# A change to a kernel

A Trainium2 kernel in raw Bass. Each change is traced through the code before it is run; then its result is given, and at the end why.

## The inputs

From the reference program:

~~~python
D_MODEL = 1024
BATCH = 1
SEQ = 256
DEPTH = 2
N_MIXERS = 3
N_ATTN_LAYERS = len(range(0, DEPTH, N_MIXERS))
N_CONV_LAYERS = len(range(1, DEPTH, N_MIXERS))
N_SGU_LAYERS = len(range(2, DEPTH, N_MIXERS))
ATTN_HEADS = 8
ATTN_HEAD_DIM = D_MODEL // (2 * ATTN_HEADS)
Q_BLOCK = 128
REL_BUCKETS = 32
REL_MAX_DIST = 128
CONV_WIDTH = 3
SGU_CHUNK = 128
SGU_GROUPS = 8
SGU_GROUP_DIM = D_MODEL // SGU_GROUPS
PEER_HEADS = 8
PEER_NKEYS = 128
PEER_EXPERTS = PEER_NKEYS * PEER_NKEYS
PEER_KEY_DIM = 256
PEER_HALF = PEER_KEY_DIM // 2
PEER_TOPK = 16
PEER_TOKEN_BLOCK = 128
EPS = 1e-6
kernel_name = "hybrid_diffattn_shortconv_gmlp_peer"
F32 = jnp.float32
_drawn_inputs = setup_inputs
def setup_inputs(seed: int = 0) -> dict:
    key = jax.random.key(seed)
    ks = iter(jax.random.split(key, 32))
    D = D_MODEL
    NA, NC, NS = N_ATTN_LAYERS, N_CONV_LAYERS, N_SGU_LAYERS
    DH = ATTN_HEAD_DIM
    def nrm(shape, scale):
        return jax.random.normal(next(ks), shape, F32) * scale
    return {
        "x": nrm((BATCH, SEQ, D), 1.0),
        "rel_bias": nrm((REL_BUCKETS, ATTN_HEADS), 0.5),
        "norm_mix": 1.0 + nrm((DEPTH, D), 0.02),
        "norm_ffn": 1.0 + nrm((DEPTH, D), 0.02),
        "attn_w_qkv": nrm((NA, D, 3 * D), D ** -0.5),
        "attn_q_gain": 1.0 + nrm((NA, DH), 0.02),
        "attn_k_gain": 1.0 + nrm((NA, DH), 0.02),
        "attn_lam_q1": nrm((NA, DH), 0.1),
        "attn_lam_k1": nrm((NA, DH), 0.1),
        "attn_lam_q2": nrm((NA, DH), 0.1),
        "attn_lam_k2": nrm((NA, DH), 0.1),
        "attn_sub_gain": 1.0 + nrm((NA, 2 * DH), 0.02),
        "attn_w_o": nrm((NA, D, D), D ** -0.5),
        "conv_w_in": nrm((NC, D, 3 * D), D ** -0.5),
        "conv_w": nrm((NC, CONV_WIDTH, D), CONV_WIDTH ** -0.5),
        "conv_w_out": nrm((NC, D, D), D ** -0.5),
        "sgu_w_in": nrm((NS, D, 2 * D), D ** -0.5),
        "sgu_v_gain": 1.0 + nrm((NS, D), 0.02),
        "sgu_w_s": nrm((NS, SGU_GROUPS, SGU_CHUNK, SGU_CHUNK), SGU_CHUNK ** -0.5),
        "sgu_b_s": 1.0 + nrm((NS, SGU_GROUPS, SGU_CHUNK), 0.02),
        "sgu_w_out": nrm((NS, D, D), D ** -0.5),
        "peer_w_q": nrm((DEPTH, D, PEER_HEADS * PEER_KEY_DIM), D ** -0.5),
        "peer_keys": nrm((DEPTH, PEER_HEADS, 2, PEER_NKEYS, PEER_HALF), PEER_HALF ** -0.5),
        "peer_u": nrm((DEPTH, PEER_EXPERTS, D), D ** -0.5),
        "peer_v": nrm((DEPTH, PEER_EXPERTS, D), 0.25),
    }
def setup_inputs(seed=0):
    import zlib
    import numpy as np
    out = dict(_drawn_inputs(seed))
    spreads = {}
    factors = {'attn_lam_q2': 2.799, 'attn_lam_k2': 5.201, 'attn_lam_k1': 2.87}
    for name, (base, spread) in spreads.items():
        noise = np.random.default_rng([zlib.crc32(name.encode()), seed]).standard_normal(out[name].shape)
        drawn = base * np.exp(spread * noise) if base else spread * noise
        out[name] = __import__('jax').numpy.asarray(drawn.astype(out[name].dtype))
    for name, factor in factors.items():
        out[name] = (out[name] * factor).astype(out[name].dtype)
    return out
~~~

## The kernel

This version passes the check below. Parts that the changes do not touch are left out, as marked.

~~~python
import math
from contextlib import ExitStack
import numpy as np
import concourse.bass as bass
from concourse import mybir
F32 = mybir.dt.float32
U32 = mybir.dt.uint32
I32 = mybir.dt.int32
ALU = mybir.AluOpType
ACT = mybir.ActivationFunctionType
AX = mybir.AxisListType
P = 128
D = 1024
SEQ = 256
DEPTH = 2
KT = D // P
HEADS = 8
DH = 64
BUCKETS = 32
MAX_DIST = 128
PH = 8
TOPK = 16
# ... lines 23 to 41 stand in the diff
    j = np.arange(FAR + 1)
    dist = 255 - j
    n = np.maximum(dist, 0)
# ... lines 45 to 47 left out
    row = np.where(n < exact, n, np.minimum(large, BUCKETS - 1))
    row = np.where(dist < 0, BUCKETS, row)
    return (np.arange(BUCKETS + 1)[:, None] == row[None, :]).astype(np.float32)
def uses(n):
    layer, block = divmod(n, 2)
# ... lines 53 to 55 left out
    if layer == 0:
        tt = of(n, "q0", "q1", "k0", "k1")
# ... lines 58 to 61 left out
        pp = of(n, "pv0", "pv1")
    else:
        tt = of(n, "x0", "x1", "z0", "z1", "g0", "g1") + of(n, *(f"keys{c}" for c in range(4) if block == 0))
        pp = of(n, *(f"in{c}" for c in range(6)))
    if n == 0:
        tt = of(0, "x0", "x1", "convw", "bias") + of(1, "x0", "x1") + of(0, "spread0", "spread1", "spread2", "spread3") + tt
        pp = (of(0, "in0", "in1", "in2", "in3") + of(1, "in0", "in1") + of(0, "in4", "in5", "pv0") + of(1, "in2")
# ... lines 69 to 77 left out
def weight_loads():
    first = [("in", 0), ("in", 1), ("in", 2), ("in", 3), ("in", 4), ("in", 5), ("out", 0), ("out", 1), ("keys", 0),
             ("wq", 0), ("wq", 3), ("wq", 1), ("wq", 2)]
    loads = [(0, *what, place) for what, place in zip(first, (0, 1, 2, 3, 0, 1, 2, 3, 0, 2, 3, 1, 0))]
# ... lines 82 to 99 stand in the diff
        self.number = {key: i for i, key in enumerate(order)}
    def bank(self, *key):
# ... lines 102 to 104 left out
    def written_sem(self, *key):
        return self.written[self.number[key] % 2]
# ... lines 107 to 113 stand in the diff
        def psum(name):
            return ctx.enter_context(nc.psum_tensor(name, [P, 512], F32))
        def sem(name):
            return ctx.enter_context(nc.semaphore(name))
        bias_dram = nc.dram_tensor("bias_by_distance", (HEADS, FAR + 1), F32, kind="Internal").ap()
        h = sb("h", [P, 2, D])
# ... lines 120 to 152 stand in the diff
        top_f = sb("top_f", [P, 2 * PH, TOPK])
        best = sb("best", [P, PH, TOPK])
        best_e = sb("best_e", [P, 2, TOPK])
        best_s = sb("best_s", [P, 2])
        pos = sb("pos", [P, 2 * TOPK], U32)
        pos2 = sb("pos2", [P, 2, 2, TOPK], U32)
        pos_f = sb("pos_f", [P, 2, 2, TOPK])
# ... lines 160 to 166 stand in the diff
        stat = sb("stat", [P, 32])
        root = sb("root", [P, 32])
# ... lines 169 to 175 stand in the diff
        subg = sb("subg", [P, P])
# ... lines 177 to 191 stand in the diff
            order = [use for n in range(WINDOWS) for use in uses(n)[k]]
            pools[name] = Pool([psum(f"{name}0"), psum(f"{name}1")], [sem(f"{name}_written{i}") for i in range(2)],
                               [sem(f"{name}_read{i}") for i in range(2)], order)
# ... lines 195 to 210 stand in the diff
        qk_ready = sem("qk_ready")
        logit_max = sem("logit_max")
# ... lines 213 to 218 left out
        idx_ready = sem("idx_ready")
        best_ready = sem("best_ready")
# ... lines 221 to 234 stand in the diff
        acc_read = sem("acc_read")
        h_done = sem("h_done")
        out_done = sem("out_done")
        dve_step = sem("dve_step")
# ... lines 239 to 258 stand in the diff
        def by_row(place):
            return place.rearrange("p (k n) -> p k n", k=KT)
# ... lines 261 to 267 left out
        def written(eng, pool, *key):
            eng.wait_ge(pool.written_sem(*key), pool.times(*key) + 1)
        block = ctx.enter_context(nc.Block())
        @block.sync
        def _(sp):
            def load(n, what, c):
                place, landed, _ = weights(n, what, c)
                if what == "keys":
                    dst = place[:, 0:2 * PH * P].rearrange("p (k d) -> p k d", d=P)
                    src = peer_keys[n // 2].rearrange("h s k d -> k (h s) d")
                else:
                    matrix = {"in": in_dram[n // 2], "out": out_w_dram[n // 2], "wq": peer_w_q[n // 2]}[what]
# ... lines 280 to 293 stand in the diff
                    else:
                        written(sp, pp, 1 if m == 0 and was == "in" else m, f"{was}{at}")
                last[place] = n, what, c
                load(n, what, c)
            for b in range(2):
                sp.wait_ge(h_done, b + 1)
                sp.dma_start(out_dram[b], h[:, b, :]).then_inc(out_done, 16)
            sp.wait_ge(out_done, 32)
        @block.gpsimd
        def _(pool):
            nc.gpsimd.memset(ident[:, :], 0.0).then_inc(pool_step, 1)
            pool.wait_ge(pool_step, 1)
            nc.gpsimd.affine_select(out=ident[:, :], in_=ident[:, :], compare_op=ALU.not_equal, fill=1.0, base=0,
                                    pattern=[[-1, P]], channel_multiplier=1).then_inc(ident_made, 1)
            nc.gpsimd.memset(reverse[:, :], 0.0).then_inc(pool_step, 1)
            pool.wait_ge(pool_step, 2)
# ... lines 310 to 350 stand in the diff
                return pool.bank(*key)
            def project(n, what, c, src):
                place, landed, count = weights(n, what, c)
                pe.wait_ge(landed, count)
                use = f"{what}{c}"
# ... lines 356 to 362 stand in the diff
                    t = nc.tensor.transpose(bank[:, j * P:(j + 1) * P], tile, ident[:, :])
                t.then_inc(tt.written_sem(n, use), 1)
            def tiles(src, first):
                return [src[:, (first + j) * P:(first + j + 1) * P] for j in range(4)]
            def logits(n, pair):
                nk = (n + 1) * P
                for m in range(2):
                    use = f"logits{pair}{m}"
                    bank = take(ss, n, use)
                    for i in range(2):
                        mm = nc.tensor.matmul(bank[:, i * SEQ:i * SEQ + nk], qTa[m * DH:(m + 1) * DH, 2 * pair + i, :],
                                              kTh[m * DH:(m + 1) * DH, 2 * pair + i, 0:nk], start=True, stop=True)
                    mm.then_inc(ss.written_sem(n, use), 1)
# ... lines 376 to 379 left out
            def mix_values(n, c):
                copied(pe, tt, *((n, f"attn{c}{kb}") for kb in range(n + 1)))
                copied(pe, pp, *((m, f"in{k}") for m in range(n + 1) for k in (4, 5)))
                bank = take(pp, n, f"pv{c}")
                for i in range(4):
                    head = 4 * c + i
                    for kb in range(n + 1):
                        mm = nc.tensor.matmul(bank[:, i * P:(i + 1) * P], aT[:, kb, i, :],
                                              vrows[:, kb, head * P:(head + 1) * P], start=(kb == 0), stop=(kb == n))
                mm.then_inc(pp.written_sem(n, f"pv{c}"), 1)
            def turn_input(n, src):
                pe.wait_ge(xn_ready, mixer_input(n))
# ... lines 392 to 394 left out
            def turn_keys(n, chunks):
                place, landed, count = weights(n, "keys", 0)
                pe.wait_ge(landed, count)
                for c in chunks:
                    transpose4(n, f"keys{c}", tiles(place, 4 * c))
            def start():
                pe.wait_ge(small_in, SMALL * 16)
                nc.tensor.transpose(take(tt, 0, "convw")[:, 0:24], cw_rows[:, :], ident[0:24, 0:24]).then_inc(
                    tt.written_sem(0, "convw"), 1)
                pe.wait_ge(dve_step, 1)
                nc.tensor.matmul(take(tt, 0, "bias")[0:HEADS, 0:FAR + 1], rel[:, :], hot, start=True, stop=True).then_inc(
                    tt.written_sem(0, "bias"), 1)
            def side(n, q):
                layer, b = divmod(n, 2)
# ... lines 409 to 418 left out
                if q == 7 and n == 0:
                    pe.wait_ge(bias_in, 16)
# ... lines 421 to 427 stand in the diff
                        project(1, "in", c, x1T)
                if mix_q == 8 and layer == 0:
# ... lines 430 to 469 left out
                if q == min(PROJECT_AT[n]):
                    pe.wait_ge(xn_ready, expert_input(n))
# ... lines 472 to 474 left out
                if q in SCORE_AT[n]:
# ... lines 476 to 479 left out
                    bank = take(ss, n, f"score{c}")
                    for j in range(4):
                        mm = nc.tensor.matmul(bank[:, j * P:(j + 1) * P], qT[:, j, :], keysT[:, 4 * c + j, :], start=True, stop=True)
                    mm.then_inc(ss.written_sem(n, f"score{c}"), 1)
                if q in PROJECT_AT[n]:
                    if n == 0 and q == 23:
                        turn_keys(n, range(1, 4))
# ... lines 487 to 518 stand in the diff
                act.wait_ge(lam_sum, 2)
                nc.scalar.activation(lam_s[:, :], lam_s[:, :], ACT.Exp).then_inc(lam_exp, 1)
                act.wait_ge(consts_made, 4)
# ... lines 522 to 528 stand in the diff
                turn_at = 2 if n == 0 else 1
                def copy(pool, use, dst, scale=1.0, of=n):
# ... lines 531 to 534 left out
                    nc.scalar.activation(dst, src, ACT.Copy, scale=scale).then_inc(pool.read_sem(of, use), 1)
# ... lines 536 to 538 left out
                if q == turn_at and n != 1:
                    for c in range(2):
# ... lines 541 to 546 stand in the diff
                    for c in range(2):
                        copy(tt, f"x{c}", x1T[:, 4 * c:4 * c + 4, :], of=1)
# ... lines 549 to 598 left out
                if q in RANKED_AT[n]:
                    c = RANKED_AT[n][q]
                    act.wait_ge(best_ready, 4 * n + c + 1)
                    nc.scalar.activation(best_e[:, :, :], best_e[:, :, :], ACT.Exp).then_inc(best_exp, 1)
                if q in PROJECT_AT[n]:
                    c = PROJECT_AT[n][q]
                    if n == 0 and q == 23:
                        copy_keys(range(1, 4))
# ... lines 607 to 620 stand in the diff
                     (subg[:, :], sub_gain[0:1, :].partition_broadcast(P))]
            small += [(lam4[:, i, :], v[0:1, :].partition_broadcast(P)) for i, v in enumerate((lam_q1, lam_k1, lam_q2, lam_k2))]
            for i, gain in enumerate((q_gain, k_gain)):
                for m in range(2):
                    small.append((qg[m * DH:(m + 1) * DH, i:i + 1], gain[0:1, :].rearrange("a d -> d a")))
# ... lines 626 to 649 stand in the diff
            def link(ins):
                done[0] += 1
                ins.then_inc(dve_step, 1)
                dve.wait_ge(dve_step, done[0])
            def rms(src3, count, dim):
# ... lines 655 to 666 left out
                for _ in range(3):
                    if count == 1:
                        link(nc.vector.scalar_tensor_tensor(out=t, in0=v, scalar=y, in1=y, op0=ALU.mult, op1=ALU.mult))
                    else:
# ... lines 671 to 679 stand in the diff
                b = window % 2
                dve.wait_ge(v_used, SLOTS * (window + 1))
                for half in range(2):
                    hh = h[:, b, half * 512:(half + 1) * 512]
                    link(nc.vector.tensor_tensor(hh, hh, acc[half][:, :], ALU.add))
                dve.sem_inc(acc_read, 1)
                if window >= WINDOWS - 2:
                    dve.sem_inc(h_done, 1)
            def norm_queries(n):
# ... lines 689 to 692 left out
                dve.sem_inc(qk_ready, 1)
            def add_bias(n, pair):
                nk = (n + 1) * P
                first_key = SEQ - nk
                for m in range(2):
# ... lines 698 to 700 left out
                    at = 4 * (pair % 2) + m
                    link(nc.vector.tensor_tensor(ex[:, at:at + 3:2, 0:nk], src,
                                                 bias[:, 2 * pair:2 * pair + 2, first_key:first_key + nk], ALU.add))
                    dve.sem_inc(ss.read_sem(*key), 1)
            def negative_max(n):
                link(nc.vector.tensor_reduce(mx[:, :], ex[:, :, 0:(n + 1) * P], AX.X, ALU.max))
                link(nc.vector.tensor_scalar(mx[:, :], mx[:, :], -1.0, None, ALU.mult))
                dve.sem_inc(logit_max, 1)
            def difference(n, c):
# ... lines 710 to 721 left out
                dve.sem_inc(attn_ready, 1)
            def convolve(b):
# ... lines 724 to 732 left out
                dve.sem_inc(yT_ready, 1)
            def top16(values, tops, indices):
# ... lines 735 to 746 left out
                for v, t, i in zip(values, tops, indices):
                    last = nc.vector.max_index(i[:, 8:16], t[:, 8:16], v)
                link(last)
            def best_keys(n, c):
# ... lines 751 to 753 left out
                dve.sem_inc(score_used, 1)
# ... lines 755 to 761 left out
            def find_rows(n, c):
                layer = n // 2
                place = pos[:, :].rearrange("p (j k) -> p j k", j=2)
# ... lines 765 to 771 left out
                link(nc.vector.tensor_tensor(by_half, by_half, top_f[:, 4 * c:4 * c + 4, :].unsqueeze(2).to_broadcast([P, 4, TOPK, TOPK]),
                                             ALU.mult))
                link(nc.vector.tensor_reduce(row_f[:, :, :, :].rearrange("p j s k -> p (j s k)"), pick[:, :, :], AX.X, ALU.add))
                index = idx_f[:, :].rearrange("p (j k) -> p j k", j=2)
                link(nc.vector.scalar_tensor_tensor(out=index, in0=row_f[:, :, 0, :], scalar=float(NKEYS), in1=row_f[:, :, 1, :],
                                                    op0=ALU.mult, op1=ALU.add))
                at = n * SLOTS + c * 2 * TOPK
                link(nc.vector.tensor_scalar(idx[:, at:at + 2 * TOPK], idx_f[:, :], float(layer * EXPERTS), None, ALU.add))
                dve.sem_inc(idx_ready, 1)
            def gate(n, c):
                pair = best[:, 2 * c:2 * c + 2, :]
                link(nc.vector.tensor_tensor(best_e[:, :, :], pair, pair[:, :, 0:1].to_broadcast([P, 2, TOPK]), ALU.subtract))
                dve.sem_inc(best_ready, 1)
                dve.wait_ge(best_exp, 4 * n + c + 1)
                link(nc.vector.tensor_reduce(best_s[:, :], best_e[:, :, :], AX.X, ALU.add))
                link(nc.vector.reciprocal(best_s[:, :], best_s[:, :]))
                at = n * SLOTS + c * 2 * TOPK
                g3 = gates[:, at:at + 2 * TOPK].rearrange("p (h k) -> p h k", h=2)
                link(nc.vector.tensor_tensor(g3, best_e[:, :, :], best_s[:, :].unsqueeze(2).to_broadcast([P, 2, TOPK]), ALU.mult))
            def start():
                dve.wait_ge(consts_made, 1)
                dve.wait_ge(small_in, SMALL * 16)
                link(nc.vector.tensor_copy(iota_f[:, :], iota_i[:, :]))
                dve.sem_inc(consts_made, 1)
                link(nc.vector.tensor_scalar(qg[:, 0:1], qg[:, 0:1], DH ** -0.5, None, ALU.mult))
                dve.sem_inc(consts_made, 1)
                link(nc.vector.tensor_scalar(subg[:, :], subg[:, :], 1.0 - LAM_INIT, None, ALU.mult))
                for i in range(2):
                    pair = lam4[:, 2 * i, :]
                    link(nc.vector.tensor_tensor(pair, pair, lam4[:, 2 * i + 1, :], ALU.mult))
                    link(nc.vector.tensor_reduce(lam_s[:, i:i + 1], pair, AX.X, ALU.add))
                    dve.sem_inc(lam_sum, 1)
# ... lines 804 to 808 left out
                dve.sem_inc(tt.read_sem(0, "convw"), 1)
                written(dve, tt, 0, "bias")
                link(nc.vector.tensor_copy(bias_rows, tt.bank(0, "bias")[0:HEADS, 0:FAR + 1]))
                dve.sem_inc(tt.read_sem(0, "bias"), 1)
                dve.sem_inc(consts_made, 1)
            def side(n, q):
                layer, b = divmod(n, 2)
                mix_q = q + SOONER[n]
# ... lines 817 to 828 stand in the diff
                        written(dve, tt, *key)
                        link(nc.vector.tensor_copy(bias[:, 2 * c:2 * c + 2, :].rearrange("p h k -> p (h k)"), tt.bank(*key)[:, :]))
                        dve.sem_inc(tt.read_sem(*key), 1)
                if layer == 0:
# ... lines 833 to 840 left out
                    if mix_q == 18:
# ... lines 842 to 846 left out
                        dve.sem_inc(y_ready, 1)
                else:
                    if q == 8:
# ... lines 850 to 853 left out
                        dve.sem_inc(z_ready, 1)
                    if q == 10:
                        convolve(b)
                if q == OUT_AT[n] + 2:
                    for c in range(2):
                        key = (n, f"out{c}")
                        written(dve, pp, *key)
# ... lines 861 to 868 stand in the diff
                    best_pairs(n, PAIRS_AT[n][q])
# ... lines 870 to 919 stand in the diff
PROJECT_AT = at_ticks((22, 23, 24, 25), (17, 19, 22, 25))
SCORE_AT = at_ticks((23, 25, 28, 31), (18, 21, 24, 27))
KEYS_AT = at_ticks((24, 27, 30, 33), (19, 22, 25, 29))
PAIRS_AT = at_ticks((25, 28, 31, 34), (20, 23, 26, 30))
# ... lines 924 to 940 stand in the diff
        arrays[f"in_{name}_dram"] = a
        args.append(nc.dram_tensor(f"in_{name}_dram", a.shape, mybir.dt.from_np(a.dtype), kind="ExternalInput").ap())
# ... lines 943 to 946 left out
~~~

## The check

Each version is built for the chip and then run in the instruction-level simulator with its race detector on. The run must end, and the outputs must be finite and agree with the reference within bounds. A version can fail by a data race, a semaphore race, a deadlock, NaN or inf, wrong values, a read of memory that it has not written, or a refusal by the build. The simulator fills memory that was never written with NaN and refuses most reads of bytes that still belong to an earlier tile. The race detector takes semaphore waits and drains, with what follows from them, as order. Queue order serves between TensorE's matmuls and transposes, except in the row-tile case below; on another engine it does not order a compute instruction's write after an earlier compute instruction's read, whatever the distance. It also counts as data races, when nothing orders them, two engines on one PSUM bank and 32-partition quadrant, reads included; two matmuls from different row tiles of one tiling mode into one bank and quadrant; and two Pool instructions in which different Q7 cores both read or both write the same 16 partitions, the cores being counted from each operand's start partition. A wait on an engine's compute instruction covers its earlier compute instructions. Most reads of SBUF or PSUM bytes last written under another tensor's name are refused, padding included.

## Change 1, to the kernel above

~~~diff
--- before.py
+++ after.py
@@ -23,19 +23,17 @@
 NKEYS = 128
 EXPERTS = NKEYS * NKEYS
 SLOTS = PH * TOPK
-GROUP = 8
-GROUPS = SLOTS // GROUP
-TICKS = 2 * GROUPS
+PACE = 4
+TICKS = SLOTS // PACE
 LATE = 6
 TAIL = 4
-RING = 4
+RING = 8
+DIAGS = 4
 WINDOWS = DEPTH * (SEQ // P)
-KEPT = (0, 2, 4)
 CHUNK = 512
 EPS = 1e-6
 LAM_INIT = 0.8 - 0.6 * math.exp(-0.3 * 0)
 FAR = 383
-GELU_C = math.sqrt(2.0 / math.pi)
 LOW = -3.0e38
 MASKED = -1.0e30
 def bucket_one_hot():
@@ -82,18 +80,11 @@
     later = []
     for n in range(1, WINDOWS):
         if n > 1:
-            later += [(n, "in", c) for c in range(6) if not (n == 3 and c in KEPT)]
+            later += [(n, "in", c) for c in range(6)]
         if n % 2 == 0:
             later.append((n, "keys", 0))
         later += [(n, what, c) for what, cs in (("out", 2), ("wq", 4)) for c in range(cs)]
-    ring_no = 1
-    for what in later:
-        if what[0] == 2 and what[1] == "in" and what[2] in KEPT:
-            loads.append((*what, 4 + KEPT.index(what[2])))
-        else:
-            loads.append((*what, ring_no % 2))
-            ring_no += 1
-    return loads
+    return loads + [(*what, i % 2) for i, what in enumerate(later, 1)]
 class Pool:
     def __init__(self, banks, written, read, order):
         self.banks, self.written, self.read = banks, written, read
@@ -107,7 +98,7 @@
     def times(self, *key):
         return self.number[key] // 2
 def build(nc, x, rel_bias, norm_mix, norm_ffn, w_qkv, q_gain, k_gain, lam_q1, lam_k1, lam_q2, lam_k2,
-          sub_gain, w_o, conv_w_in, conv_w, conv_w_out, peer_w_q, peer_keys, peer_u, peer_v, one_hot, out):
+          sub_gain, w_o, conv_w_in, conv_w, conv_w_out, peer_w_q, peer_keys, peer_uv, one_hot, out):
     with ExitStack() as ctx:
         def sb(name, shape, dt=F32):
             return ctx.enter_context(nc.sbuf_tensor(name, shape, dt))
@@ -120,33 +111,29 @@
         xf = sb("xf", [P, 2, D])
         xT = sb("xT", [P, KT, P])
         yT = xT
-        gain_mix = sb("gain_mix", [P, D])
-        gain_ffn = sb("gain_ffn", [P, D])
+        gain_row = sb("gain_row", [P, D])
         ident = sb("ident", [P, P])
         reverse = sb("reverse", [P, P])
         wring = sb("wring", [P, 2, KT * CHUNK])
         rows = sb("rows", [P, 3 * D])
-        room = sb("room", [P, len(KEPT), KT * CHUNK])
-        def part(which, at, size, pattern=None, **sizes):
-            view = room[:, which, at:at + size]
-            return view.rearrange(pattern, **sizes) if pattern else view
-        rows1 = part(0, 0, 2 * D)
-        vrows = part(0, 2 * D, 2 * D, "p (b d) -> p b d", b=2)
-        bias = part(1, 0, HEADS * SEQ, "p (h k) -> p h k", h=HEADS)
-        ex = part(1, HEADS * SEQ, 8 * SEQ, "p (i k) -> p i k", i=8)
-        attn = part(2, 0, 4 * SEQ, "p (i k) -> p i k", i=4)
-        aT = part(2, 4 * SEQ, 8 * P, "p (b i q) -> p b i q", b=2, i=4)
+        ring = sb("ring", [P, RING, 2 * D])
+        rows1 = sb("rows1", [P, 2 * D])
+        vrows = sb("vrows", [P, 2, D])
+        bias = sb("bias", [P, HEADS, SEQ])
         kT = sb("kT", [P, HEADS * SEQ + 16])
         qTa = sb("qTa", [P, HEADS, P])
-        attn_flat = part(2, 0, 4 * SEQ)
-        hot = attn_flat[0:BUCKETS + 1, 0:FAR + 1]
-        bias_rows = attn_flat[0:HEADS, 2 * SEQ:2 * SEQ + FAR + 1]
         scratch = sb("scratch", [P, 2 * D])
         xn = scratch[:, D:2 * D]
+        ex = rows[:, D:3 * D].rearrange("p (i k) -> p i k", i=8)
+        attn = scratch[:, 0:D].rearrange("p (i k) -> p i k", i=4)
+        aT = scratch[:, D:2 * D].rearrange("p (b i q) -> p b i q", b=2, i=4)
         qT = sb("qT", [P, 4, P])
         keysT = sb("keysT", [P, 2 * PH, NKEYS])
         score = sb("score", [P, 2, 4, NKEYS])
         pick = sb("pick", [P, 4 * TOPK, TOPK])
+        pick_flat = pick[:, :, :].rearrange("p a c -> p (a c)")
+        hot = pick_flat[0:BUCKETS + 1, 0:FAR + 1]
+        bias_rows = pick_flat[0:HEADS, 512:512 + FAR + 1]
         cand = pick[:, 0:2 * TOPK, :].rearrange("p (j a) c -> p j a c", j=2)
         top = sb("top", [P, 2 * PH, TOPK])
         top_i = sb("top_i", [P, 2 * PH, TOPK], U32)
@@ -160,7 +147,6 @@
         row_f = sb("row_f", [P, 2, 2, TOPK])
         idx_f = sb("idx_f", [P, 2 * TOPK])
         idx = sb("idx", [P, WINDOWS * SLOTS], U32)
-        idx_now = sb("idx_now", [P, 2, 4 * GROUP], U32)
         gates = sb("gates", [P, WINDOWS * SLOTS])
         iota_i = sb("iota_i", [P, TOPK], I32)
         iota_f = sb("iota_f", [P, TOPK])
@@ -169,7 +155,7 @@
         root_t = sb("root_t", [P, 32])
         mx = sb("mx", [P, 8])
         sums = sb("sums", [P, 8])
-        lam4 = sb("lam4", [P, 4, DH])
+        lam4 = score[:, 0, 0:2, :].rearrange("p a (b d) -> p (a b) d", b=2)
         lam_s = sb("lam_s", [P, 2])
         neg_lam = sb("neg_lam", [P, 1])
         qg = sb("qg", [P, 2])
@@ -177,15 +163,10 @@
         cw_rows = sb("cw_rows", [24, P])
         cw = sb("cw", [P, 24])
         rel = sb("rel", [BUCKETS + 1, HEADS])
-        ring_u = sb("ring_u", [P, RING, D])
-        ring_v = sb("ring_v", [P, RING, D])
-        dots = sb("dots", [P, GROUP])
-        gelu_a = sb("gelu_a", [P, GROUP])
-        gelu_b = sb("gelu_b", [P, GROUP])
-        gelu_e = sb("gelu_e", [P, GROUP])
-        dots_g = sb("dots_g", [P, GROUP])
-        weight = sb("weight", [P, GROUP])
-        diag = sb("diag", [P, GROUP, P])
+        dots = sb("dots", [P, RING])
+        gelu = sb("gelu", [P, RING])
+        weight = sb("weight", [P, RING])
+        diag = sb("diag", [P, DIAGS, P])
         acc = [psum("acc0"), psum("acc1")]
         pools = {}
         for k, name in enumerate(("pp", "tt", "ss")):
@@ -195,16 +176,15 @@
         pp, tt, ss = pools["pp"], pools["tt"], pools["ss"]
         loads = weight_loads()
         held_at = {}
-        for place in range(4 + len(KEPT)):
+        for place in range(4):
             for i, load in enumerate(load for load in loads if load[3] == place):
                 held_at[load[:3]] = place, i
         x_in = [sem("x_in0"), sem("x_in1")]
-        mix_gain_in = sem("mix_gain_in")
-        ffn_gain_in = sem("ffn_gain_in")
+        gain_in = sem("gain_in")
         small_in = sem("small_in")
         bias_out = sem("bias_out")
         bias_in = sem("bias_in")
-        w_in = [sem(f"w_in{i}") for i in range(4 + len(KEPT))]
+        w_in = [sem(f"w_in{i}") for i in range(4)]
         ident_made = sem("ident_made")
         consts_made = sem("consts_made")
         xn_ready = sem("xn_ready")
@@ -221,14 +201,9 @@
         best_exp = sem("best_exp")
         lam_sum = sem("lam_sum")
         lam_exp = sem("lam_exp")
-        idx_copied = sem("idx_copied")
-        u_in = [sem(f"u_in{i}") for i in range(RING)]
-        v_in = [sem(f"v_in{i}") for i in range(RING)]
-        gather_turn = sem("gather_turn")
+        uv_in = [sem(f"uv_in{i}") for i in range(RING)]
         dot_done = sem("dot_done")
-        gelu_step = sem("gelu_step")
-        gelu_arg = sem("gelu_arg")
-        gelu_exp = sem("gelu_exp")
+        gelu_done = sem("gelu_done")
         weight_ready = sem("weight_ready")
         diag_ready = sem("diag_ready")
         v_used = sem("v_used")
@@ -239,20 +214,26 @@
         pool_step = sem("pool_step")
         x_dram = x.rearrange("a (b p) d -> (a b) p d", p=P)
         out_dram = out.rearrange("a (b p) d -> (a b) p d", p=P)
-        u_dram = peer_u.rearrange("l e d -> (l e) d")
-        v_dram = peer_v.rearrange("l e d -> (l e) d")
+        uv_dram = peer_uv.rearrange("l e d -> (l e) d")
         zT = kT[:, 0:KT * (SEQ + 2)].rearrange("p (c t) -> p c t", c=KT)
         kTh = kT[:, 0:HEADS * SEQ].rearrange("p (h t) -> p h t", h=HEADS)
         in_dram = [w_qkv[0], conv_w_in[0]]
         out_w_dram = [w_o[0], conv_w_out[0]]
         def chunk_of(matrix, c):
             return matrix.rearrange("(k p) n -> p k n", p=P)[:, :, c * CHUNK:(c + 1) * CHUNK]
-        x1T = diag
         xn1 = xf[:, 1, :]
-        places = [wring[:, 0, :], wring[:, 1, :]] + [ring[:, :, :].rearrange("p r d -> p (r d)") for ring in (ring_u, ring_v)]
-        places += [room[:, i, :] for i in range(len(KEPT))]
+        def front(first, count, pattern=None, **sizes):
+            view = ring[:, first:first + count, :].rearrange("p r d -> p (r d)")
+            return view.rearrange(pattern, **sizes) if pattern else view
+        places = [wring[:, 0, :], wring[:, 1, :], front(0, 2), front(2, 2)]
+        x1T = ring[:, 4, 0:D].rearrange("p (k t) -> p k t", k=KT)
+        spread_rows = front(5, 1, "p (h k) -> p h k", h=HEADS)
+        def ring_at(s):
+            return (s + 6) % RING
+        def slot(s):
+            return ring[:, ring_at(s), :], uv_in[ring_at(s)], 16 * (s // RING + 1)
         def weights(n, what, c):
-            if what == "in" and (n == 1 or n == 3 and c in KEPT):
+            if what == "in" and n == 1:
                 n -= 1
             place, before = held_at[(n, what, c)]
             return places[place], w_in[place], 16 * (before + 1)
@@ -280,14 +261,12 @@
                     dst, src = by_row(place), chunk_of(matrix, c)
                 sp.dma_start(dst, src).then_inc(landed, 16)
             sp.dma_start(h[:, 0, :], x_dram[0]).then_inc(x_in[0], 16)
-            sp.dma_start(gain_mix[:, :], norm_mix[0:1, :].partition_broadcast(P)).then_inc(mix_gain_in, 16)
+            sp.dma_start(gain_row[:, :], norm_mix[0:1, :].partition_broadcast(P)).then_inc(gain_in, 16)
             last = {}
             for n, what, c, place in loads:
                 if (n, what, c) == (0, "in", 1):
                     sp.wait_ge(small_in, SMALL * 16)
-                if place >= 4:
-                    written(sp, pp, 1, "pv1")
-                elif place in last:
+                if place in last:
                     m, was, at = last[place]
                     if was == "keys":
                         written(sp, tt, m, "keys3")
@@ -310,41 +289,44 @@
             nc.gpsimd.affine_select(out=reverse[:, :], in_=reverse[:, :], compare_op=ALU.not_equal, fill=1.0, base=1 - P,
                                     pattern=[[1, P]], channel_multiplier=1).then_inc(ident_made, 1)
             nc.gpsimd.iota(iota_i[:, :], [[1, TOPK]], base=0, channel_multiplier=0).then_inc(consts_made, 1)
-            def gather(table, ring, used, landed, slot_no, first, column):
-                if not (first and slot_no < RING):
-                    pool.wait_ge(used, slot_no - (RING - 1))
-                    if not isinstance(slot_no, int):
-                        pool.sem_inc(gather_turn, 1)
-                r = column % RING
-                nc.gpsimd.indirect_dma_start(
-                    ring[:, r, :], None, table,
-                    bass.IndirectOffsetOnAxis(idx_now[:, column // 32, column % 32:column % 32 + 1], 0),
-                ).then_inc(landed[r], 16)
-            def quarter_windows(pair, first):
-                for q in range(2):
-                    pool.wait_ge(idx_ready, 2 * pair + (q + 1))
-                    if not first:
-                        for r in range(RING):
-                            pool.wait_ge(v_in[r], 16 * 16 * pair + 128 * (q - 2) + 128)
-                    nc.gpsimd.tensor_copy(idx_now[:, q, :], idx[:, bass.ds(64 * pair + 32 * q, 32)]).then_inc(idx_copied, 1)
-                    pool.wait_ge(idx_copied, 2 * pair + (q + 1))
-                    for s in range(4):
-                        if first and q == 0 and s == 1:
+            for n in range(WINDOWS):
+                for k in range(SLOTS):
+                    s = n * SLOTS + k
+                    if k % (2 * TOPK) == 0:
+                        pool.wait_ge(idx_ready, s // (2 * TOPK) + 1)
+                    if s < RING:
+                        if ring_at(s) == 0:
+                            written(pool, pp, 0, "wq0")
+                        elif ring_at(s) == 2:
                             written(pool, pp, 0, "wq3")
-                        for j in range(GROUP):
-                            column = 32 * q + GROUP * s + j
-                            gather(u_dram, ring_u, dot_done, u_in, 64 * pair + column, first, column)
-                            if not (first and column < GROUP):
-                                gather(v_dram, ring_v, v_used, v_in, 64 * pair + (column - GROUP), first,
-                                       (column - GROUP) % 64)
-            quarter_windows(0, True)
-            with nc.gpsimd.Fori(1, WINDOWS * SLOTS // 64) as pair:
-                quarter_windows(pair, False)
-            for j in range(GROUP):
-                last = WINDOWS * SLOTS - GROUP + j
-                gather(v_dram, ring_v, v_used, v_in, last, False, 64 - GROUP + j)
+                        elif ring_at(s) == 4:
+                            written(pool, pp, 1, "in5")
+                        elif ring_at(s) == 5:
+                            written(pool, tt, 0, "spread3")
+                    else:
+                        pool.wait_ge(v_used, s - RING + 1)
+                    dst, landed, _ = slot(s)
+                    nc.gpsimd.indirect_dma_start(dst, None, uv_dram,
+                                                 bass.IndirectOffsetOnAxis(idx[:, s:s + 1], 0)).then_inc(landed, 16)
         @block.tensor
         def _(pe):
+            added, allowed = [0], [0]
+            def add_experts(most):
+                for _ in range(most):
+                    s = added[0]
+                    if s >= allowed[0]:
+                        return
+                    added[0] += 1
+                    n, k = divmod(s, SLOTS)
+                    if n and k == 0:
+                        pe.wait_ge(acc_read, n)
+                    row, landed, count = slot(s)
+                    pe.wait_ge(landed, count)
+                    pe.wait_ge(diag_ready, s + 1)
+                    for half in range(2):
+                        mm = nc.tensor.matmul(acc[half][:, :], diag[:, s % DIAGS, :], row[:, D + half * 512:D + (half + 1) * 512],
+                                              start=(k == 0), stop=(k == SLOTS - 1))
+                    mm.then_inc(v_used, 1)
             def take(pool, *key):
                 if pool.times(*key):
                     pe.wait_ge(pool.read_sem(*key), pool.times(*key))
@@ -356,7 +338,10 @@
                 bank = take(pp, n, use)
                 for k in range(KT):
                     mm = nc.tensor.matmul(bank[:, :], src[:, k, :], by_row(place)[:, k, :], start=(k == 0), stop=(k == KT - 1))
-                mm.then_inc(pp.written_sem(n, use), 1)
+                    if k == KT - 1:
+                        mm.then_inc(pp.written_sem(n, use), 1)
+                    if k % 2:
+                        add_experts(1)
             def transpose4(n, use, tiles):
                 bank = take(tt, n, use)
                 for j, tile in enumerate(tiles):
@@ -421,7 +406,7 @@
                     pe.wait_ge(ident_made, 2)
                     for c in range(4):
                         bank = take(tt, n, f"spread{c}")
-                        nc.tensor.matmul(bank[:, :], reverse[:, :], ex[:, 2 * c:2 * c + 2, :].rearrange("p h k -> p (h k)"),
+                        nc.tensor.matmul(bank[:, :], reverse[:, :], spread_rows[:, 2 * c:2 * c + 2, :].rearrange("p h k -> p (h k)"),
                                          start=True, stop=True).then_inc(tt.written_sem(n, f"spread{c}"), 1)
                 if n == 0:
                     for c in {6: [0], 7: [1]}.get(q, []):
@@ -487,32 +472,15 @@
                     project(n, "wq", PROJECT_AT[n][q], xT)
                     if n == 0 and q == 22:
                         turn_keys(n, [0])
-            def add_experts(group, slots, first, last):
-                for j in slots:
-                    pe.wait_ge(v_in[j % RING], group * 32 + 16 * (j // RING + 1))
-                    pe.wait_ge(diag_ready, group * GROUP + (j + 1))
-                    for half in range(2):
-                        mm = nc.tensor.matmul(acc[half][:, :], diag[:, j, :], ring_v[:, j % RING, half * 512:(half + 1) * 512],
-                                              start=(first and j == 0), stop=(last and j == GROUP - 1))
-                    mm.then_inc(v_used, 1)
-            def step(s, half):
-                if s > 0:
-                    g = s - 1
-                    if g % GROUPS == 0 and g and half == 0:
-                        pe.wait_ge(acc_read, g // GROUPS)
-                    add_experts(g, HALVES[half], g % GROUPS == 0, g % GROUPS == GROUPS - 1)
             pe.wait_ge(ident_made, 1)
             for q in range(TICKS - LATE):
                 side(0, q)
-            for tick in range(BUSY):
-                step(tick // 2, tick % 2)
+            for tick in range(WINDOWS * TICKS + 1):
+                allowed[0] = PACE * tick
                 n, q = divmod(tick + TICKS - LATE, TICKS)
                 if n < WINDOWS:
                     side(n, q)
-            alone = BUSY // 2
-            with nc.tensor.Fori(alone - 1, WINDOWS * GROUPS - 1) as group:
-                add_experts(group, range(GROUP), False, False)
-            add_experts(WINDOWS * GROUPS - 1, range(GROUP), False, True)
+                add_experts(WINDOWS * SLOTS)
         @block.scalar
         def _(act):
             def start():
@@ -522,7 +490,7 @@
                 act.dma_start(bias_dram, bias_rows).then_inc(bias_out, 16)
                 act.wait_ge(bias_out, 16)
                 spread = bass.AP(tensor=bias_dram.tensor, offset=0, ap=[[1, P], [FAR + 1, HEADS], [1, SEQ]])
-                act.dma_start(ex[:, :, :], spread).then_inc(bias_in, 16)
+                act.dma_start(spread_rows, spread).then_inc(bias_in, 16)
             def side(n, q):
                 layer, b = divmod(n, 2)
                 mix_q = q + SOONER[n]
@@ -541,6 +509,11 @@
                         copy(tt, f"x{c}", xT[:, 4 * c:4 * c + 4, :])
                 if 2 <= q <= 7 and (layer == 1 or n == 0 and q <= 5):
                     copy(pp, f"in{q - 2}", rows[:, (q - 2) * CHUNK:(q - 1) * CHUNK])
+                if (n, q) in GAIN_AT:
+                    i = GAIN_AT.index((n, q)) + 1
+                    act.wait_ge(xn_ready, GAIN_AFTER[i])
+                    vector = norm_ffn if i % 2 else norm_mix
+                    act.dma_start(gain_row[:, :], vector[GAIN_LAYER[i]:GAIN_LAYER[i] + 1, :].partition_broadcast(P)).then_inc(gain_in, 16)
                 if q == 2 and n == 0:
                     start()
                 if q == 6 and n == 0:
@@ -607,14 +580,16 @@
                     copy(pp, f"wq{c}", rows[:, c * CHUNK:(c + 1) * CHUNK])
                     if n == 0 and q == 22:
                         copy_keys([0])
-            def step(s):
-                act.wait_ge(gelu_arg, s + 1)
-                nc.scalar.activation(gelu_e[:, :], gelu_b[:, :], ACT.Exp, scale=-2.0 * GELU_C).then_inc(gelu_exp, 1)
+            def weigh(s):
+                r = s % RING
+                act.wait_ge(dot_done, s + 1)
+                nc.scalar.activation(gelu[:, r:r + 1], dots[:, r:r + 1], ACT.Gelu_apprx_tanh).then_inc(gelu_done, 1)
+                act.wait_ge(gelu_done, s + 1)
+                nc.scalar.activation(weight[:, r:r + 1], gelu[:, r:r + 1], ACT.Copy, scale=gates[:, s:s + 1]).then_inc(weight_ready, 1)
                 act.wait_ge(weight_ready, s + 1)
-                for j in range(GROUP):
-                    if not (isinstance(s, int) and s == 0):
-                        act.wait_ge(v_used, s * GROUP + (j + 1 - GROUP))
-                    nc.scalar.activation(diag[:, j, :], ident[:, :], ACT.Copy, scale=weight[:, j:j + 1]).then_inc(diag_ready, 1)
+                if s >= DIAGS:
+                    act.wait_ge(v_used, s - DIAGS + 1)
+                nc.scalar.activation(diag[:, s % DIAGS, :], ident[:, :], ACT.Copy, scale=weight[:, r:r + 1]).then_inc(diag_ready, 1)
             act.dma_start(h[:, 1, :], x_dram[1]).then_inc(x_in[1], 16)
             small = [(hot, one_hot), (rel[0:BUCKETS, :], rel_bias),
                      (cw_rows[:, :], conv_w[0].rearrange("w (c p) -> (w c) p", p=P)),
@@ -626,24 +601,16 @@
             assert len(small) == SMALL
             for dst, src in small:
                 act.dma_start(dst, src).then_inc(small_in, 16)
-            act.dma_start(gain_ffn[:, :], norm_ffn[0:1, :].partition_broadcast(P)).then_inc(ffn_gain_in, 16)
             for q in range(TICKS - LATE):
                 side(0, q)
-            for tick in range(BUSY):
-                if tick % 2:
-                    step(tick // 2)
+            for tick in range(WINDOWS * TICKS):
+                for k in range(PACE):
+                    weigh(tick * PACE + k)
                 n, q = divmod(tick + TICKS - LATE, TICKS)
                 if q < TAIL:
                     side(n - 1, q + TICKS)
                 if n < WINDOWS:
                     side(n, q)
-                if n == 1 and q == 20:
-                    act.wait_ge(xn_ready, 4)
-                    act.dma_start(gain_mix[:, :], norm_mix[1:2, :].partition_broadcast(P)).then_inc(mix_gain_in, 16)
-                    act.dma_start(gain_ffn[:, :], norm_ffn[1:2, :].partition_broadcast(P)).then_inc(ffn_gain_in, 16)
-            alone = BUSY // 2
-            with nc.scalar.Fori(alone, WINDOWS * GROUPS) as s:
-                step(s)
         @block.vector
         def _(dve):
             done = [0]
@@ -671,9 +638,9 @@
                         link(nc.vector.tensor_tensor(t, v, y, ALU.mult))
                         link(nc.vector.tensor_tensor(t, t, y, ALU.mult))
                     link(nc.vector.scalar_tensor_tensor(out=y, in0=t, scalar=1.5, in1=y, op0=ALU.add, op1=ALU.mult))
-            def norm(b, gain, dst):
+            def norm(b, dst):
                 rms(h[:, b:b + 1, :], 1, D)
-                link(nc.vector.scalar_tensor_tensor(out=dst, in0=h[:, b, :], scalar=root[:, 0:1], in1=gain[:, :],
+                link(nc.vector.scalar_tensor_tensor(out=dst, in0=h[:, b, :], scalar=root[:, 0:1], in1=gain_row[:, :],
                                                     op0=ALU.mult, op1=ALU.mult))
                 dve.sem_inc(xn_ready, 1)
             def finish(window):
@@ -817,12 +784,12 @@
                 if q == (1 if n == 0 else 0) and n != 1:
                     if n == 0:
                         dve.wait_ge(x_in[0], 16)
-                    dve.wait_ge(mix_gain_in, 16 * (layer + 1))
-                    norm(b, gain_mix, xn[:, :])
+                    dve.wait_ge(gain_in, 16 * (0, 0, 3, 5)[n] if n else 16)
+                    norm(b, xn[:, :])
                     if n == 0:
                         start()
                         dve.wait_ge(x_in[1], 16)
-                        norm(1, gain_mix, xn1)
+                        norm(1, xn1)
                 if q == 7 and n == 0:
                     for c in range(4):
                         key = (n, f"spread{c}")
@@ -861,8 +828,8 @@
                         hh = h[:, b, c * CHUNK:(c + 1) * CHUNK]
                         link(nc.vector.tensor_tensor(hh, hh, pp.bank(*key)[:, :], ALU.add))
                         dve.sem_inc(pp.read_sem(*key), 1)
-                    dve.wait_ge(ffn_gain_in, 16 * (layer + 1))
-                    norm(b, gain_ffn, xf[:, b, :])
+                    dve.wait_ge(gain_in, 16 * (2, 2, 4, 6)[n])
+                    norm(b, xf[:, b, :])
                 if q in KEYS_AT[n]:
                     best_keys(n, KEYS_AT[n][q])
                 if q in PAIRS_AT[n]:
@@ -870,50 +837,25 @@
                 if q in RANKED_AT[n]:
                     find_rows(n, RANKED_AT[n][q])
                     gate(n, RANKED_AT[n][q])
-            def dot(s, b, slots):
-                for j in slots:
-                    dve.wait_ge(u_in[j % RING], s * 32 + 16 * (j // RING + 1))
-                    row = ring_u[:, j % RING, :]
-                    nc.vector.tensor_tensor_reduce(row, row, xf[:, b, :], 1.0, 0.0, ALU.mult, ALU.add,
-                                                   dots[:, j:j + 1]).then_inc(dot_done, 1)
-            def weigh(s):
-                fresh = isinstance(s, int) and s == 0
-                dve.wait_ge(dot_done, s * GROUP + GROUP)
-                nc.vector.scalar_tensor_tensor(out=gelu_a[:, :], in0=dots[:, :], scalar=0.044715, in1=dots[:, :],
-                                               op0=ALU.mult, op1=ALU.mult).then_inc(gelu_step, 1)
-                dve.wait_ge(gelu_step, s * 5 + 1)
-                nc.vector.scalar_tensor_tensor(out=gelu_b[:, :], in0=gelu_a[:, :], scalar=1.0, in1=dots[:, :],
-                                               op0=ALU.add, op1=ALU.mult).then_inc(gelu_arg, 1)
-                nc.vector.tensor_tensor(dots_g[:, :], dots[:, :], gates[:, bass.ds(s * GROUP, GROUP)], ALU.mult).then_inc(gelu_step, 1)
-                dve.wait_ge(gelu_exp, s + 1)
-                nc.vector.tensor_scalar(gelu_e[:, :], gelu_e[:, :], 1.0, None, ALU.add).then_inc(gelu_step, 1)
-                dve.wait_ge(gelu_step, s * 5 + 3)
-                nc.vector.reciprocal(gelu_e[:, :], gelu_e[:, :]).then_inc(gelu_step, 1)
-                dve.wait_ge(gelu_step, s * 5 + 4)
-                if not fresh:
-                    dve.wait_ge(diag_ready, s * GROUP)
-                nc.vector.tensor_tensor(weight[:, :], gelu_e[:, :], dots_g[:, :], ALU.mult).then_inc(gelu_step, 1)
-                dve.wait_ge(gelu_step, s * 5 + 5)
-                dve.sem_inc(weight_ready, 1)
+            def dot(s):
+                row, landed, count = slot(s)
+                b = s // SLOTS % 2
+                dve.wait_ge(landed, count)
+                nc.vector.tensor_tensor_reduce(row[:, 0:D], row[:, 0:D], xf[:, b, :], 1.0, 0.0, ALU.mult, ALU.add,
+                                               dots[:, s % RING:s % RING + 1]).then_inc(dot_done, 1)
             link(nc.vector.memset(rel[BUCKETS:BUCKETS + 1, :], MASKED))
             for q in range(TICKS - LATE):
                 side(0, q)
-            for tick in range(BUSY):
-                s, half = divmod(tick, 2)
-                dot(s, (s // GROUPS) % 2, HALVES[half])
-                if half:
-                    weigh(s)
-                if tick % TICKS == 1 and s:
-                    finish(s // GROUPS - 1)
+            for tick in range(WINDOWS * TICKS):
+                for k in range(PACE):
+                    dot(tick * PACE + k)
+                if tick % TICKS == 1 and tick > 1:
+                    finish(tick // TICKS - 1)
                 n, q = divmod(tick + TICKS - LATE, TICKS)
                 if q < TAIL:
                     side(n - 1, q + TICKS)
                 if n < WINDOWS:
                     side(n, q)
-            alone = BUSY // 2
-            with nc.vector.Fori(alone, WINDOWS * GROUPS) as s:
-                dot(s, 1, range(GROUP))
-                weigh(s)
             finish(WINDOWS - 1)
 def at_ticks(first, later):
     return [{q: c for c, q in enumerate(first if n == 0 else later)} for n in range(WINDOWS)]
@@ -924,17 +866,19 @@
 RANKED_AT = at_ticks((25, 29, 32, 35), (21, 24, 28, 31))
 SOONER = (0, 6, 0, 0)
 OUT_AT = (19, 14, 12, 12)
-BUSY = (WINDOWS - 1) * TICKS + LATE
-HALVES = (range(0, GROUP // 2), range(GROUP // 2, GROUP))
 SMALL = 12
+GAIN_AT = ((0, 3), (1, 18), (2, 3), (2, 16), (3, 3))
+GAIN_AFTER = (0, 2, 4, 5, 6, 7)
+GAIN_LAYER = (0, 0, 1, 1, 1, 1)
 _INS = ['x', 'rel_bias', 'norm_mix', 'norm_ffn', 'attn_w_qkv', 'attn_q_gain', 'attn_k_gain', 'attn_lam_q1', 'attn_lam_k1',
         'attn_lam_q2', 'attn_lam_k2', 'attn_sub_gain', 'attn_w_o', 'conv_w_in', 'conv_w', 'conv_w_out', 'peer_w_q',
-        'peer_keys', 'peer_u', 'peer_v']
+        'peer_keys', 'peer_uv']
 def kernel(**inputs):
     import concourse.bacc as bacc
     from concourse.bass_utils import run_bass_kernel_spmd
     nc = bacc.Bacc("TRN2", target_bir_lowering=False, num_devices=1)
     arrays, args = {}, []
+    inputs["peer_uv"] = np.concatenate([inputs["peer_u"], inputs["peer_v"]], axis=-1)
     given = {name: np.ascontiguousarray(inputs[name]) for name in _INS}
     given["one_hot"] = bucket_one_hot()
     for name, a in given.items():
~~~

### Trace

1. Hunks, in order.
 - Constants: GROUP/GROUPS go. PACE=4, TICKS=32, RING=8, DIAGS=4; KEPT goes.
 - `weight_loads`: all `in` chunks reload for n=2,3, on places 0/1.
 - `build` signature: one `peer_uv` table.
 - SBUF: `room` goes; `ring` [P,8,2048], own `rows1`, `vrows`, `bias`. `ex` moves into `rows`, `attn`/`aT` into `scratch`, `hot`/`bias_rows` into `pick`, `lam4` into `score`. One `gain_row`; `idx_now` goes; `diag` has 4 slots.
 - Semaphores: `uv_in[8]`, `gain_in`, `gelu_done`; `places`, `x1T` and `spread_rows` alias `ring`.
 - Sync: the waits for `room` go.
 - Pool: 512 unrolled gathers.
 - PE: `add_experts` with `allowed`, called inside `project` and after `side`.
 - ACT: `weigh` before `side`; gain reloads; Gelu_apprx_tanh.
 - DVE: `dot` per slot, `gain_in` counts.
 - Bottom: GAIN_AT tables, concatenated input.

2. Space, in bytes per partition. h, xf, xT, gain_row, ident, reverse: 25600. wring 32768 and rows 12288: 70656. ring 65536: 136192. rows1, vrows, bias 24576: 160768. kT 8256, qTa 4096, scratch 8192, qT 2048: 183360. keysT 8192, score 4096, pick 4096: 199744. top, top_i, top_f 3072, best 512: 203328. best_e, best_s, pos, pos2, pos_f, row_f, idx_f 1160: 204488. idx and gates 4096: 208584. iotas 128, stat/root/root_t 384, mx/sums 64, lam_s/neg_lam/qg 20: 209180. subg, cw_rows, cw, rel 1152: 210332. dots, gelu, weight 96, diag 2048: 212476. The Trainium skill's SBUF page gives about 208 KiB usable. It fits by about 350, and padding four tiny tensors to 32 bytes costs about 100.

3. Does a gather overwrite a place still read? `ring_at(s)=(s+6)%8`, so s=0,1 use 6,7, which are free. s=2 (ring 0) waits for `wq0`, s=4 (ring 2) for `wq3`; these are the last matrices in places 2 and 3. s=6 waits for `in5` of window 1 and s=7 for `spread3`. The other positions inherit the previous wait on the same queue. Whether `in5` is the last reader of `x1T` lies in omitted lines.

4. Steady ring. s=8 waits `v_used` >= 1. That increment follows PE's `diag_ready` wait, which follows `dot_done`, so both halves of the row are read. The same chain orders `dots`, `gelu` and `weight` column r against their use eight slots earlier. `diag[:, s % DIAGS, :]` is guarded by `act.wait_ge(v_used, s - DIAGS + 1)`. Closed for races.

5. Gains. `xn_ready` runs 2 after the two n=0 mixer norms, then 3, 4 (expert), 5, 6, 7, 8. GAIN_AFTER is 2, 4, 5, 6, 7. DVE waits are 16; 32, 32; 48; 64; 80; 96. Each reload is issued after the last reader of the old row and waited for before the next. Closed.

6. Aliases. `ex` in `rows[:, D:3D]`: DVE's `add_bias` follows PE logits, which follow the k transposes on PE. For n=1, the wq readers of n=0 end at q=31, before the n=1 logits on PE. `lam4` is read at DVE's start, and the first `score` write lies behind a later `xn_ready`. `hot` is read by PE before `written(dve, tt, 0, "bias")`. `rms` internals are left out, so `scratch` against `attn`/`aT` is not settled.

7. `acc` turnover. Tick 33: DVE does dots 132 to 135, needing at most slot 127, then `finish(0)`. PE adds 127 in tick 32 and waits `acc_read` before slot 128. Closed.

8. Can the engines block each other? PE sets `allowed[0] = PACE * tick`, runs `side(n, q)`, then `add_experts(WINDOWS * SLOTS)`. So after PE tick t-1, slots up to 4(t-1)-1 = 4t-5 are added. Slot 4t-4 comes only in PE tick t: inside a `project` of that tick's side, or after the side.
 DVE tick t needs slot 4t+3-8 = 4t-5 at most, added in tick t-1. DVE dots do not block.
 ACT tick t runs `weigh(4t)` before its side. With DIAGS=4 it waits `v_used` >= 4t-3, which needs slot 4t-4, so it needs PE tick t. Hence ACT's side of tick t starts only after PE is inside or past its own side of tick t.
 The replaced code ran PE's `step(tick // 2, tick % 2)` before `side`, so this knot was absent.

9. Question: does a PE side wait for ACT's side of the same tick before reaching an add? Take window 1, q=18, tick 24. SCORE_AT maps 18 to c=0, and PE issues `nc.tensor.matmul(bank[...], qT[:, j, :], keysT[...])`. `qT` holds transposed queries, so wq0 must first be copied to `rows`. That is ACT's `copy(pp, f"wq{c}", rows[...])` under `if q in PROJECT_AT[n]`, q=17, the last block of ACT's side. The copy from PSUM into `qT` stands in no printed line. DVE's printed side has no place for it common to both layers, so it lies among ACT's omitted lines, which precede the PROJECT block in `side`. A copy placed at q=17 would therefore come before the wq0 copy it depends on. So ACT's `qT` copy is at q=18 or later.

10. Tick 24 in numbers. After PE tick 23 (`allowed` 92), slots 0 to 91 are added and `v_used` is 92. ACT `weigh(96)` waits for 93. PE in `side(1, 18)` must wait for the `qT` copy; q=18 is not in PROJECT_AT (17, 19, 22, 25), so no wq `project` offers an add there. Slot 92 waits behind the score, the score behind ACT's copy, the copy behind `weigh(96)`, and that behind slot 92. The cycle closes.

11. Is it met sooner? Window 0 scores c=2 at q=28, tick 2: `weigh(8)` needs `v_used` >= 5, while PE tick 1 stopped at slot 3, so `v_used` is 4. If ACT copies at SCORE_AT ticks, as PE scores, the stop comes there. The first transposes of window 1 at q=17 have the same form: `project(..., xT)` needs xT copies made after `xn_ready` in that same PE side. The tick of that copy is left out.

12. Weighing. Space, ring reuse, gains and accumulators close. The fault is PE's side placed before its adds, while ACT's weigh for the same tick needs one of those adds: `if s >= DIAGS: act.wait_ge(v_used, s - DIAGS + 1)`. It does not depend on timing, though it rests on the inference that ACT fills `qT`. The forecast is a hang in an early tick.

Verdict before the run: it deadlocks (chance of passing: 19 in 100).

### Result

The version deadlocked.

~~~text
DeadlockException: Deadlock detected!
simulate(): machine quiescent with 20 timeline(s) still parked — deadlock:
  core 0 I-204: parked on SemWait { wait: SyncWait { sync_type: semaphore, id: 150, ant_name: Some("v_used"), wait_mode: sem_ge_imm, wait_value: Some(5), wait_reg: None }, receive_overhead_ns: 8 }
  core 0 I-2611: parked on SemWait { wait: SyncWait { sync_type: semaphore, id: 106, ant_name: Some("tt_read0"), wait_mode: sem_ge_imm, wait_value: Some(14), wait_reg: None }, receive_overhead_ns: 12 }
  core 0 I-5546: parked on SemWait { wait: SyncWait { sync_type: semaphore, id: 150, ant_name: Some("v_used"), wait_mode: sem_ge_imm, wait_value: Some(5), wait_reg: None }, receive_overhead_ns: 8 }
  core 0 I-82: parked on SemWait { wait: SyncWait { sync_type: semaphore, id: 100, ant_name: Some("pp_written0"), wait_mode: sem_ge_imm, wait_value: Some(12), wait_reg: None }, receive_overhead_ns: 0 }
  core 0 I-9781: parked on SemWait { wait: SyncWait { sync_type: semaphore, id: 140, ant_name: Some("uv_in2"), wait_mode: sem_ge_imm, wait_value: Some(32), wait_reg: None }, receive_overhead_ns: 7 }
[cut]
~~~

## Trying a fix

Steps 8 and 11 found it. `v_used` >= 5 is ACT's wait in `weigh(8)` and Pool's before slot 12. DVE's `uv_in2` >= 32 awaits slot 12. PE's `tt_read0` >= 14 stops its tick 2 side before slot 4; the awaited copy is likely ACT's, behind `weigh(8)`.

~~~diff
--- before.py
+++ after.py
@@ -605,6 +605,4 @@
                 side(0, q)
             for tick in range(WINDOWS * TICKS):
-                for k in range(PACE):
-                    weigh(tick * PACE + k)
                 n, q = divmod(tick + TICKS - LATE, TICKS)
                 if q < TAIL:
@@ -612,4 +610,6 @@
                 if n < WINDOWS:
                     side(n, q)
+                for k in range(PACE):
+                    weigh(tick * PACE + k)
         @block.vector
         def _(dve):
~~~

ACT's side of tick t now follows only `weigh` up to slot 4t-1, which needs slot 4t-5, added in PE tick t-1. PE's adds in tick t need those same weighings, also done before ACT's side. DVE's dots need no more than slot 4t-5, so the cycle opens, and the adds inside `project` stay. No count or space changes. The remaining risk is a hidden race over `scratch`, `rows` or `ring`, whose users are partly left out. Chance of passing: 70 in 100.

The patched version passed the check.

The pass confirms that the order of `weigh` and `side` on ACT closed the cycle; it does not show which left-out copy PE awaited, which the try guessed at. The patch cures the fault (the patched version was not run on a chip). ACT no longer weighs a tick's slots ahead of its side work, while the adds inside `project` stay. Running PE's `add_experts` before its `side` is another place, untested, and would leave those inner adds nothing to do.

## Why change 1 failed

The rule is the code's: each engine runs its stream in order, so work placed before an engine's side work must not need what another engine supplies only after its own side work of the same tick, where that side work in turn waits for the first engine's. Before the change PE's `step` stood before its `side` and met ACT's waits on `v_used` there. The waits are the program's own, so a chip would hang too (not run); the Trainium skill's page on debugging hangs names unsatisfiable semaphore waits as a cause.

The trace in hindsight. Step 8 decided it, with its count that ACT's tick t waits for `v_used` >= 4t-3 while PE has added slots only up to 4t-5. Step 11 then named the stop at `weigh(8)`; the message prints the 5 that is wanted, and the 4 present is the trace's count. Step 10's tick 24 is never reached; its arithmetic holds, but step 11's tick 2 comes first. Steps 9 to 11 rested on a guess, that ACT's omitted lines hold the copy that PE awaits. PE's wait on `tt_read0` supports this without naming the engine that increments it. The hang left the doubt on `scratch` in step 6 open; the patched version keeps those aliases and passed with no race reported, which settles it for the check.

To carry over. When a change moves one engine's paced work after its side work while another engine keeps it before, count for one tick the highest slot that each ring wait demands against the highest slot finished in the tick before; here the shortest ring, `diag`, was one slot short at the start of the tick and four at its end. Such a shortage is a deadlock only where the side work ahead of the missing slot waits, directly or through others, for work behind the ring wait.
